# A change to a kernel

A Trainium2 kernel in Tile. Each change is traced through the code before it is run; then its result is given, and at the end why.

## The inputs

From the reference program:

~~~python
D_MODEL = 1024
BATCH = 1
SEQ = 512
DEPTH = 1
HEAD_DIM = 64
DIFF_HEADS = 4
DIFF_QK = 2 * HEAD_DIM
DIFF_V = 2 * HEAD_DIM
DIFF_WIDTH = DIFF_HEADS * DIFF_V
SWA_Q_HEADS = 8
SWA_KV_HEADS = 2
SWA_GROUP = SWA_Q_HEADS // SWA_KV_HEADS
SWA_WIDTH = SWA_Q_HEADS * HEAD_DIM
WINDOW = 128
BLOCK = 128
MIX_WIDTH = DIFF_WIDTH + SWA_WIDTH
N_ATT_HEADS = SWA_Q_HEADS + DIFF_HEADS
COL_DQ = DIFF_HEADS * DIFF_QK
COL_DK = DIFF_HEADS * DIFF_QK
COL_DV = DIFF_HEADS * DIFF_V
COL_SQ = SWA_Q_HEADS * HEAD_DIM
COL_SK = SWA_KV_HEADS * HEAD_DIM
COL_SV = SWA_KV_HEADS * HEAD_DIM
IN_WIDTH = COL_DQ + COL_DK + COL_DV + COL_SQ + COL_SK + COL_SV
SPLITS = (COL_DQ, COL_DQ + COL_DK, COL_DQ + COL_DK + COL_DV, COL_DQ + COL_DK + COL_DV + COL_SQ, COL_DQ + COL_DK + COL_DV + COL_SQ + COL_SK)
PEER_HEADS = 8
N_KEYS = 128
N_EXPERTS = N_KEYS * N_KEYS
PEER_QUERY = 256
PEER_HALF = PEER_QUERY // 2
PEER_TOPK = 16
PEER_CHUNK = 128
LN_EPS = 1e-5
DEEPNORM_ALPHA = (2 * DEPTH) ** 0.25
def setup_inputs(seed: int = 0) -> dict:
    key = jax.random.key(seed)
    ks = jax.random.split(key, 20)
    f32 = jnp.float32
    def nrm(k, shape, s):
        return jax.random.normal(k, shape, f32) * s
    col = jnp.arange(IN_WIDTH)
    is_v = ((col >= SPLITS[1]) & (col < SPLITS[2])) | (col >= SPLITS[4])
    col_scale = jnp.where(is_v, DEEPNORM_BETA, 1.0).astype(f32)
    L, D = DEPTH, D_MODEL
    return {
        "x": nrm(ks[0], (BATCH, SEQ, D), 1.0),
        "c": nrm(ks[1], (BATCH, D), 1.0),
        "w_ada": nrm(ks[2], (L, D, 6 * D), D ** -0.5),
        "b_ada": nrm(ks[3], (L, 6 * D), 0.01),
        "w_in": nrm(ks[4], (L, D, IN_WIDTH), D ** -0.5) * col_scale,
        "lambda_q1": nrm(ks[5], (L, HEAD_DIM), 0.1),
        "lambda_k1": nrm(ks[6], (L, HEAD_DIM), 0.1),
        "lambda_q2": nrm(ks[7], (L, HEAD_DIM), 0.1),
        "lambda_k2": nrm(ks[8], (L, HEAD_DIM), 0.1),
        "subln_g": 1.0 + nrm(ks[9], (L, DIFF_V), 0.02),
        "sinks": nrm(ks[10], (L, SWA_Q_HEADS), 0.5),
        "w_out": nrm(ks[11], (L, MIX_WIDTH, D), MIX_WIDTH ** -0.5 * DEEPNORM_BETA),
        "ln1_g": 1.0 + nrm(ks[12], (L, D), 0.02),
        "ln1_b": nrm(ks[13], (L, D), 0.02),
        "w_pq": nrm(ks[14], (L, D, PEER_HEADS * PEER_QUERY), D ** -0.5),
        "sub_keys": nrm(ks[15], (L, PEER_HEADS, 2, N_KEYS, PEER_HALF), PEER_HALF ** -0.5),
        "u_tab": nrm(ks[16], (L, N_EXPERTS, D), D ** -0.5 * DEEPNORM_BETA),
        "v_tab": nrm(ks[17], (L, N_EXPERTS, D), DEEPNORM_BETA),
        "ln2_g": 1.0 + nrm(ks[18], (L, D), 0.02),
        "ln2_b": nrm(ks[19], (L, D), 0.02),
    }
def setup_inputs(seed=0):
    import zlib
    import numpy as np
    out = dict(_drawn_inputs(seed))
    spreads = {}
    factors = {'b_ada': 4.283,
     'lambda_q1': 8.0,
     'lambda_k1': 3.389,
     'lambda_q2': 4.881,
     'lambda_k2': 6.329,
     'subln_g': 7.271,
     'sinks': 5.878,
     'ln2_g': 2.909,
     'ln2_b': 2.842}
    for name, (base, spread) in spreads.items():
        noise = np.random.default_rng([zlib.crc32(name.encode()), seed]).standard_normal(out[name].shape)
        drawn = base * np.exp(spread * noise) if base else spread * noise
        out[name] = __import__('jax').numpy.asarray(drawn.astype(out[name].dtype))
    for name, factor in factors.items():
        out[name] = (out[name] * factor).astype(out[name].dtype)
    return out
~~~

## The kernel

This version passes the check below. Parts that the changes do not touch are left out, as marked.

~~~python
import math
from contextlib import ExitStack
import numpy as np
import concourse.bass as bass
import concourse.tile as tile
from concourse import mybir
from concourse.masks import make_identity
from concourse._compat import with_exitstack
F32 = mybir.dt.float32
F32R = mybir.dt.float32r
BF = mybir.dt.bfloat16
I32 = mybir.dt.int32
U32 = mybir.dt.uint32
AF = mybir.ActivationFunctionType
OP = mybir.AluOpType
AX = mybir.AxisListType
P = 128
D = 1024
S = 512
NT = S // P
KB = D // P
H = 8
K16 = 16
# ... lines 24 to 40 stand in the diff
    dma = nc.sync.dma_start
    dbg = dbg or {}
    const = ctx.enter_context(tc.tile_pool(name="const", bufs=1))
    stream = ctx.enter_context(tc.tile_pool(name="stream", bufs=1))
    hpool = ctx.enter_context(tc.tile_pool(name="hpool", bufs=1))
    dram = ctx.enter_context(tc.tile_pool(name="dram", bufs=1, space=bass.MemoryType.DRAM))
    ident = const.tile([P, P], F32, name="ident")
    make_identity(nc, ident)
    iota = const.tile([P, P], F32, name="iota")
    mhalf = const.tile([P, 1], F32, name="mhalf")
    nc.vector.memset(mhalf, -0.5)
    modc = const.tile([P, 48], F32, name="modc")
    bada = const.tile([P, 48], F32, name="bada")
# ... lines 54 to 61 stand in the diff
            tc.add_manual_dep(ins.ins, pace[0].ins.name,
                              mybir.DependencyInfo(mybir.DependencyClass.NoSync, mybir.DependencyReason.DATA),
                              reason="spread over the blocks")
    def split(src, shape, eng_hi=None):
        hi = stream.tile(shape, F32R, name="hi", tag="hi", bufs=3)
        lo = stream.tile(shape, F32R, name="lo", tag="lo", bufs=3)
        nc.scalar.copy(hi, src)
        split.last = nc.vector.tensor_sub(lo, src, hi.bitcast(F32))
        return hi, lo
    def load_raw(src, shape):
        raw = stream.tile(shape, F32, name="raw", tag="raw", bufs=3)
        dma(raw, src)
        return raw
    def mm3(ps, lh, ll, rh, rl, first, last):
# ... lines 76 to 96 stand in the diff
    psA = pro.enter_context(tc.tile_pool(name="psA", bufs=8, space=bass.MemoryType.PSUM))
    def bank(shape=None):
        t = psA.tile([P, 512], F32, name="bank", tag="bank", bufs=8)
        return t
    def row_of(pool, cols, name):
        row = pool.tile([P, D], F32, name=name, tag=name)
        for g in range(2):
            ps = bank()
            for i in range(4):
                k = g * 4 + i
                nc.tensor.matmul(ps[:, i * P:(i + 1) * P], cols[:, k:k + 1].to_broadcast([P, P]), ident,
                                 start=True, stop=True)
            nc.scalar.copy(row[:, g * 512:(g + 1) * 512], ps)
        return row
    at_stack = ExitStack()
    mixp = at_stack.enter_context(tc.tile_pool(name="mixp", bufs=1, reuse_waits="tile"))
    mh = mixp.tile([P, KB, S], F32R, name="mh")
    ml = mixp.tile([P, KB, S], F32R, name="ml")
    gp_stack = ExitStack()
    at = gp_stack.enter_context(tc.tile_pool(name="at", bufs=1, reuse_waits="tile"))
    pg = gp_stack.enter_context(tc.tile_pool(name="pg", bufs=1, reuse_waits="tile"))
    csil = pg.tile([P, D], F32, name="csil")
    dma(csil, A["c"].partition_broadcast(P))
    nc.scalar.activation(csil, csil, AF.Silu)
    dma(bada, A["b_ada"])
    scale1 = const.tile([P, KB], F32, name="scale1")
    scale2 = const.tile([P, KB], F32, name="scale2")
    def gemv(which, b):
        n = which * KB + b
        c1 = slice(n, n + 1)
        w = pg.tile([P, D], F32, name="wada", tag="wada", bufs=3)
        dma(w, A["w_adaT"][n])
        junk = pg.tile([P, D], F32, name="junk", tag="junk", bufs=1)
        paced(nc.vector.scalar_tensor_tensor(junk, w, 1.0, csil, op0=OP.mult, op1=OP.mult, accum_out=modc[:, c1]))
        if which in (1, 4):
            sc = scale1 if which == 1 else scale2
            nc.vector.tensor_scalar(sc[:, b:b + 1], modc[:, c1], bada[:, c1], 1.0, op0=OP.add, op1=OP.add)
        else:
            nc.vector.tensor_add(modc[:, c1], modc[:, c1], bada[:, c1])
    def rest_mod():
        for w in (2, 4, 3, 5):
            for b in range(KB):
                gemv(w, b)
                yield
    def cols(which):
        return modc[:, which * KB:(which + 1) * KB]
    def drain(g, n=None):
        i = 0
        while n is None or i < n:
            try:
                next(g)
            except StopIteration:
                return False
            i += 1
        return True
    rest = rest_mod()
    dvn = at.tile([P, NT, 640], F32, name="dvn")
    def proj_T(src, pool, name, tag, bufs):
        hi, lo = split(load_raw(src, [P, KB, P]), [P, KB, P])
        ps = bank()
        for k in range(KB):
            mm3(ps, hi[:, k, :], lo[:, k, :], hh[:, k, :], hl[:, k, :], k == 0, k == KB - 1)
            if k % 2:
                yield
        t = pool.tile([P, S], F32, name=name, tag=tag, bufs=bufs)
        nc.scalar.copy(t, ps)
        return t
    pe_order = ExitStack()
    pe_order.enter_context(tc.manual_schedule(engines={mybir.EngineType.PE}))
    pv = [bank() for _ in range(NT)]
    pt4 = [bank() for _ in range(4)]
    for c in range(4):
        for j in range(2):
# ... lines 170 to 173 left out
            dma(xt, A["xT"][:, k, :])
            if j == 0:
                dv_hl = split(load_raw(A["w_dv"][c], [P, 2, 512]), [P, 2, 512])
                t4_hl = split(load_raw(A["w_k4"][c], [P, 2, 512]), [P, 2, 512])
            nc.vector.tensor_scalar(xt, xt, scale1[:, k:k + 1], modc[:, k:k + 1], op0=OP.mult, op1=OP.add)
            nc.scalar.copy(hh[:, k, :], xt)
            nc.vector.tensor_sub(hl[:, k, :], xt, hh[:, k, :].bitcast(F32))
            for t in range(NT):
# ... lines 182 to 187 left out
    for t in range(4):
        q = at.tile([P, S], F32, name="qk", tag="qk", bufs=6)
        nc.scalar.copy(q, pt4[t])
        qk4.append(q)
    for t in range(NT):
        nc.scalar.copy(dvn[:, t, 0:512], pv[t])
    dma(iota, A["iota"].partition_broadcast(P))
    subg = at.tile([P, P], F32, name="subg")
    dma(subg, A["subln_g"].partition_broadcast(P))
    nc.vector.tensor_scalar_mul(subg, subg, 1.0 - LAM0)
    sink = at.tile([P, 8], F32, name="sink")
    dma(sink, A["sinks"].partition_broadcast(P))
    lv = at.tile([P, 4, 64], F32, name="lv")
    dma(lv, A["lam"].partition_broadcast(P))
    lj = at.tile([P, 64], F32, name="lj")
    ls = at.tile([P, 2], F32, name="ls")
    for i in range(2):
        nc.vector.scalar_tensor_tensor(lj, lv[:, 2 * i, :], 1.0, lv[:, 2 * i + 1, :], op0=OP.mult, op1=OP.mult,
                                       accum_out=ls[:, i:i + 1])
    nc.scalar.activation(ls, ls, AF.Exp)
    nlam = at.tile([P, 1], F32, name="nlam")
    nc.vector.scalar_tensor_tensor(nlam, ls[:, 1:2], -LAM0, ls[:, 0:1], op0=OP.add, op1=OP.subtract)
    def to_mix_T(k, m):
        ps = bank()
        for t in range(NT):
            nc.tensor.transpose(ps[:, t * P:(t + 1) * P], m[:, t, :], ident)
        nc.scalar.copy(mh[:, k, :], ps)
# ... lines 215 to 217 left out
    def diff_a(h, dq, dk):
        bias = at.tile([P, S], F32, name="dbias", tag="dbias", bufs=2)
        dma(bias, A["dbias"][h])
        mx, nmx, z, rz = (small(n, [P, 8]) for n in ("mx", "nmx", "z", "rz"))
        cc = small("cc", [P, NT])
        av = at.tile([P, 10, P], F32, name="a", tag="a", bufs=2)
        for qb in (3, 2, 1, 0):
# ... lines 225 to 227 left out
            for m in range(2):
# ... lines 229 to 233 left out
                pace[0] = nc.vector.tensor_tensor_reduce(s[:, :nk], ps[:, :nk], bias[:, (3 - qb) * P:], op0=OP.add, op1=OP.max,
                                               scale=0.125, scalar=LOWEST, accum_out=mx[:, j:j + 1])
                sm.append(s)
            fill()
            nc.vector.tensor_scalar_mul(nmx[:, hs], mx[:, hs], -1.0)
            for m in range(2):
                j = 2 * qb + m
                nc.scalar.activation(sm[m][:, :nk], sm[m][:, :nk], AF.Exp, bias=nmx[:, j:j + 1],
                                     accum_out=z[:, j:j + 1])
            nc.vector.reciprocal(rz[:, hs], z[:, hs])
            nc.vector.scalar_tensor_tensor(cc[:, qb:qb + 1], z[:, 2 * qb:2 * qb + 1], rz[:, 2 * qb + 1:2 * qb + 2],
                                           nlam, op0=OP.mult, op1=OP.mult)
            o0 = qb * (qb + 1) // 2
            a = av[:, o0:o0 + qb + 1, :].rearrange("p k c -> p (k c)")
            nc.vector.scalar_tensor_tensor(a, sm[1][:, :nk], cc[:, qb:qb + 1], sm[0][:, :nk],
                                           op0=OP.mult, op1=OP.add)
# ... lines 250 to 254 left out
    def diff_b(h, st):
        av, rz = st
        pend = None
        ss = small("ss", [P, NT])
        o = at.tile([P, NT, P], F32, name="o", tag="o", bufs=2)
        po = bank()
        for qb in (3, 2, 1, 0):
# ... lines 262 to 264 left out
            for kb in range(qb + 1):
                nc.tensor.transpose(pt[:, kb * P:(kb + 1) * P], av[:, o0 + kb, :], ident)
            aT = at.tile([P, S], F32, name="aT", tag="aT", bufs=3)
            nc.scalar.copy(aT[:, :nk], pt[:, :nk])
# ... lines 269 to 274 left out
        for qb in range(NT):
            oj = at.tile([P, P], F32, name="oj", tag="oj", bufs=1)
            nc.scalar.activation(o[:, qb, :], po[:, qb * P:(qb + 1) * P], AF.Copy, scale=rz[:, 2 * qb:2 * qb + 1])
            nc.scalar.activation(oj, o[:, qb, :], AF.Square, accum_out=ss[:, qb:qb + 1])
        r = rsqrt_eps(at, ss, NT, 1.0 / P)
        for qb in range(NT):
            nc.vector.scalar_tensor_tensor(o[:, qb, :], o[:, qb, :], r[:, qb:qb + 1], subg, op0=OP.mult, op1=OP.mult)
        return h, o
    def swa_a(j, sq, sk):
        bias = at.tile([P, 2, 256], F32, name="wbias", tag="wbias", bufs=2)
        for g in range(2):
            dma(bias[:, g, :], A["wbias"][j + 4 * g])
        mx, nmx, z, rz, es = (small(n, [P, NT, 2]) for n in ("mx", "nmx", "z", "rz", "es"))
        sk2 = sink[:, j:j + 5:4]
        av = at.tile([P, NT, 2, 256], F32, name="a", tag="a", bufs=2)
        for qb in range(NT):
# ... lines 291 to 293 left out
            pss = [bank() for _ in range(2)]
# ... lines 295 to 299 left out
            for g in range(2):
                pg_ = pss[g][:, :nk]
                pace[0] = nc.vector.tensor_tensor_reduce(s[:, g, :nk], pg_, bias[:, g, 256 - nk:], op0=OP.add, op1=OP.max,
                                               scale=0.125, scalar=LOWEST, accum_out=mx[:, qb, g:g + 1])
# ... lines 304 to 307 left out
            for g in range(2):
                nc.scalar.activation(s[:, g, :nk], s[:, g, :nk], AF.Exp, bias=nmx[:, qb, g:g + 1],
                                     accum_out=z[:, qb, g:g + 1])
        nc.vector.tensor_add(es, nmx, sk2[:, None, :].to_broadcast([P, NT, 2]))
# ... lines 312 to 315 left out
    def swa_av(po, qb, aT):
        k0 = max(qb - 1, 0)
        nkb = qb + 1 - k0
        for g in range(2):
            for kb in range(nkb):
                c0 = qb * P + 64 * g
                nc.tensor.matmul(po[:, c0:c0 + 64], aT[:, g, kb * P:(kb + 1) * P],
                                 dvn[:, k0 + kb, 512 + 64 * g:576 + 64 * g], start=(kb == 0), stop=(kb == nkb - 1))
    def swa_b(j, st):
        av, rz = st
        pend = None
        o = at.tile([P, NT, P], F32, name="o", tag="o", bufs=2)
        po = bank()
        for qb in range(NT):
# ... lines 330 to 333 left out
            for g in range(2):
                for kb in range(nkb):
                    nc.tensor.transpose(pt[:, g * 256 + kb * P:g * 256 + (kb + 1) * P],
                                        av[:, qb, g, kb * P:(kb + 1) * P], ident)
            aT = at.tile([P, 2, 256], F32, name="waT", tag="aT", bufs=3)
            nc.scalar.copy(aT[:, :, :nk], pt.rearrange("p (g c) -> p g c", g=2)[:, :, :nk])
# ... lines 340 to 345 left out
        nc.vector.tensor_tensor(o.rearrange("p t (g e) -> p t g e", g=2),
                                po.rearrange("p (t g e) -> p t g e", t=NT, g=2),
                                rz[:, :, :, None].to_broadcast([P, NT, 2, 64]), op=OP.mult)
# ... lines 349 to 352 left out
    def out_mm(t, ks):
        ts_ = slice(t * P, (t + 1) * P)
        if t not in pw:
            pw[t] = [bank() for _ in range(2)]
        for k in ks:
# ... lines 358 to 360 left out
            yield
    def qk(b):
        return proj_T(A["w_inT"][b], at, "qk", "qk", 6)
    def filler():
        for u in (2, 3):
            q = yield from qk(u)
            k = yield from qk(4 + u)
            proj[u] = (q, k)
        svT = yield from proj_T(A["w_inT"][13], pg, "svT", "svT", 1)
        sk = yield from proj_T(A["w_inT"][12], at, "skp", "skp", 1)
        ps = bank()
        for t in range(NT):
            nc.tensor.transpose(ps[:, t * P:(t + 1) * P], svT[:, t * P:(t + 1) * P], ident)
        nc.scalar.copy(dvn[:, :, 512:640], ps.rearrange("p (t c) -> p t c", t=NT))
        for j in range(4):
            q = yield from qk(8 + j)
# ... lines 377 to 379 left out
    def fill():
        quota[0] += quota[1]
        while quota[0] >= 1.0:
            quota[0] -= 1.0
            if not drain(flow, 1):
                return
    stage_a, stage_b = {}, {}
    per = (5, 5, 7, 10, 5, 4, 4, 0, 0, 0)
    for u in range(10):
        while u < 8 and u not in proj:
            drain(flow, 1)
# ... lines 391 to 398 left out
        drain(rest, 4)
    drain(flow)
    drain(rest)
    gp_stack.close()
    lt = at_stack.enter_context(tc.tile_pool(name="lt", bufs=1, reuse_waits="tile"))
    for k in range(KB):
        raw = load_raw(A["w_out"][k], [P, D])
        hi = lt.tile([P, D], F32R, name=f"wo_h{k}")
        lo = lt.tile([P, D], F32R, name=f"wo_l{k}")
        nc.scalar.copy(hi, raw)
        nc.vector.tensor_sub(lo, raw, hi.bitcast(F32))
        wo.append((hi, lo))
    ln1g = lt.tile([P, D], F32, name="ln1g")
    dma(ln1g, A["ln1_g"].partition_broadcast(P))
    ln1b = lt.tile([P, D], F32, name="ln1b")
    dma(ln1b, A["ln1_b"].partition_broadcast(P))
    lnc = lt.tile([P, 2, KB], F32, name="lnc")
    dma(lnc, A["ln1_c"])
    hs_c = lt.tile([P, 2, KB], F32, name="hs_c")
    nc.vector.tensor_mul(hs_c[:, 0], lnc[:, 0], scale2)
    nc.vector.tensor_mul(hs_c[:, 1], lnc[:, 1], scale2)
    nc.vector.tensor_add(hs_c[:, 1], hs_c[:, 1], cols(3))
    g1row = row_of(lt, cols(2), "g1row")
    h2h = hpool.tile([P, KB, S], F32R, name="h2h", tag="hh")
    h2l = hpool.tile([P, KB, S], F32R, name="h2l", tag="hl")
    def post_ln(t):
        pre = lt.tile([P, D], F32, name="pre", tag="pre", bufs=2)
        xt = lt.tile([P, D], F32, name="xin", tag="xin", bufs=2)
        dma(xt, A["x"][t])
        def half(s, i):
            nc.vector.tensor_mul(pre[:, s], pw[t][i], g1row[:, s])
            nc.vector.scalar_tensor_tensor(pre[:, s], xt[:, s], ALPHA, pre[:, s], op0=OP.mult, op1=OP.add)
        normalize(lt, pre, half)
        return pre, xt
    def post_T(t, pre):
        for g in range(2):
            ps = bank()
            for j in range(4):
                k = 4 * g + j
                nc.tensor.transpose(ps[:, j * P:(j + 1) * P], pre[:, k * P:(k + 1) * P], ident)
            hT = lt.tile([P, 4, P], F32, name="hT", tag="hT", bufs=2)
            for j in range(4):
                k = 4 * g + j
                nc.scalar.activation(hT[:, j, :], ps[:, j * P:(j + 1) * P], AF.Identity,
                                     bias=hs_c[:, 1, k:k + 1], scale=hs_c[:, 0, k:k + 1])
            d = (slice(None), slice(4 * g, 4 * g + 4), slice(t * P, (t + 1) * P))
            nc.scalar.copy(h2h[d], hT)
            nc.vector.tensor_sub(h2l[d], hT, h2h[d].bitcast(F32))
    def post_x(t, pre, x1):
        nc.vector.tensor_mul(x1, pre, ln1g)
        nc.vector.tensor_add(x1, x1, ln1b)
        dma(x1_d[t], x1)
        if "x1" in dbg:
            dma(dbg["x1"][t * P:(t + 1) * P, :], x1)
        if t == 0:
            sc2row = row_of(lt, scale2, "rowtmp")
            h2 = pre
            nc.vector.tensor_mul(h2, x1, sc2row)
            sh2row = row_of(lt, cols(3), "rowtmp")
            nc.vector.tensor_add(h2, h2, sh2row)
            dma(h2_d, h2)
            g2row = row_of(lt, cols(5), "rowtmp")
            dma(g2_d, g2row[0:1, :])
    ln = {}
    drain(out_mm(0, range(KB)))
    ln[0] = post_ln(0)
    drain(out_mm(1, range(KB)))
    post_T(0, ln[0][0])
# ... lines 467 to 476 stand in the diff
    pe_order.close()
# ... lines 478 to 484 stand in the diff
    nc.vector.tensor_copy(lev, iota[:, 0:K16, None].to_broadcast([P, K16, K16]))
    def top16(src, v, ix):
        nc.vector.max(v[:, 0:8], src)
        nc.vector.max_index(ix[:, 0:8], v[:, 0:8], src)
        nc.vector.match_replace(src, v[:, 0:8], src, LOWEST)
        nc.vector.max(v[:, 8:16], src)
        nc.vector.max_index(ix[:, 8:16], v[:, 8:16], src)
    q_stack = ExitStack()
    pq = q_stack.enter_context(tc.tile_pool(name="pq", bufs=1, reuse_waits="tile"))
    skT = pq.tile([P, 16, NKEY], F32, name="skT")
    dma(skT, A["skT"])
    def scores(b, qT):
        ps = bank()
        for t in range(NT):
# ... lines 499 to 505 stand in the diff
        return split(load_raw(A["u_T"][e], [P, KB, P]), [P, KB, P])
# ... lines 507 to 512 stand in the diff
            mm3(ps, hi[:, k, :], lo[:, k, :], h2h[:, k, :], h2l[:, k, :], k == 0, k == KB - 1)
        qT = pq.tile([P, S], F32, name="qT", tag="qT", bufs=3)
        nc.scalar.copy(qT, ps)
        if b >= 14:
            early[b - 14] = u_split(b - 14)
        if prev:
            scores(*prev)
        prev = (b, qT)
# ... lines 521 to 539 stand in the diff
                                v4[:, :, 1, None, 0:8].to_broadcast([P, H, 7, 8]), op=OP.add)
# ... lines 541 to 556 stand in the diff
        nc.vector.tensor_copy(qf, pu)
        nc.vector.tensor_scalar(ex, pf, 72.0, 0.0, op0=OP.subtract, op1=OP.max)
        nc.vector.tensor_add(ab[:, 0], qf, ex)
        nc.vector.scalar_tensor_tensor(ex, qf, 8.0, ex, op0=OP.mult, op1=OP.add)
        nc.vector.tensor_scalar(qf, pf, 16.0, 8.0, op0=OP.is_ge, op1=OP.mult)
# ... lines 562 to 568 stand in the diff
            eq = pool.tile([P, H, K16, K16], BF, name="eq", tag="go", bufs=2)
            nc.vector.tensor_tensor(eq, ab[:, s, :, None, :].to_broadcast([P, H, K16, K16]),
                                    lev[:, None].to_broadcast([P, H, K16, K16]), op=OP.is_equal)
            yield 1.1
            nc.vector.tensor_mul(eq, eq, ixx)
            yield 1.1
            for w in (8, 4, 2):
# ... lines 576 to 720 stand in the diff
        else:
            hi, lo = (b[:, n - NKEY + 4, :] for b in tail[1:])
            nc.scalar.copy(hi, raw)
            nc.vector.tensor_sub(lo, raw, hi.bitcast(F32))
        a = acts.pop(e)
        if a is None:
# ... lines 727 to 742 stand in the diff
            mm3(pacc[t][f], wh[:, ts_], wl[:, ts_], hi[:, fs], lo[:, fs], n == 0, n == NKEY - 1)
    c2 = 0.0
# ... lines 745 to 758 stand in the diff
            g2r, ln2g, ln2b = (fin.tile([P, D], F32, name=nm) for nm in ("g2r", "ln2g", "ln2b"))
            dma(g2r, g2_d[0].partition_broadcast(P))
            dma(ln2g, A["ln2_g"].partition_broadcast(P))
            dma(ln2b, A["ln2_b"].partition_broadcast(P))
# ... lines 763 to 774 stand in the diff
                    nc.vector.scalar_tensor_tensor(pre[t][:, s], xr[t][:, s], ALPHA, pre[t][:, s],
                                                   op0=OP.mult, op1=OP.add)
                normalize(vp, pre[t], half)
                for f in range(2):
                    fs = slice(f * 512, (f + 1) * 512)
                    nc.vector.tensor_mul(pre[t][:, fs], pre[t][:, fs], ln2g[:, fs])
                    nc.vector.tensor_add(pre[t][:, fs], pre[t][:, fs], ln2b[:, fs])
                    dma(out[t][:, fs], pre[t][:, fs])
            finish(0, (acc0[:, 0:512], acc0[:, 512:1024]))
# ... lines 784 to 797 stand in the diff
    x = np.asarray(inp["x"])[0]
    w_in = np.asarray(inp["w_in"])[0]
    arr = {}
    arr["x"] = c(x.reshape(NT, P, D))
    arr["xT"] = c(x.T.reshape(KB, P, S).transpose(1, 0, 2))
    arr["c"] = c(np.asarray(inp["c"])[0])
    arr["w_adaT"] = c(np.asarray(inp["w_ada"])[0].T.reshape(48, P, D))
    arr["b_ada"] = c(np.asarray(inp["b_ada"])[0].reshape(48, P).T)
    def kblk(w):
        n = w.shape[1] // P
        return c(w.reshape(KB, P, n, P).transpose(2, 1, 0, 3))
    qk = [w_in[:, 0:1024]]
    sq = w_in[:, 1536:2048].reshape(D, 2, 4, 64)
    qk.append(sq.transpose(0, 2, 1, 3).reshape(D, 512))
    qk.append(w_in[:, 2048:2304])
    arr["w_inT"] = kblk(np.concatenate(qk, axis=1))
    arr["w_dv"] = c(w_in[:, 1024:1536].reshape(4, 2, P, 512).transpose(0, 2, 1, 3))
    k4 = np.concatenate([qk[0][:, o:o + P] for o in (0, 512, P, 512 + P)], axis=1)
    arr["w_k4"] = c(k4.reshape(4, 2, P, 512).transpose(0, 2, 1, 3))
    arr["lam"] = c(np.concatenate([np.asarray(inp[k])[0] for k in ("lambda_q1", "lambda_k1", "lambda_q2", "lambda_k2")]).reshape(4, 64))
    arr["subln_g"] = c(np.asarray(inp["subln_g"])[0])
    arr["sinks"] = c(np.asarray(inp["sinks"])[0])
    w_out = np.asarray(inp["w_out"])[0]
    swa = w_out[512:].reshape(2, 4, 64, D).transpose(1, 0, 2, 3).reshape(512, D)
    arr["w_out"] = c(np.concatenate([w_out[:512], swa]).reshape(KB, P, D))
    arr["ln1_c"] = c(np.stack([np.asarray(inp[k])[0].reshape(KB, P).T for k in ("ln1_g", "ln1_b")], axis=1))
    for k in ("ln1_g", "ln1_b", "ln2_g", "ln2_b"):
        arr[k] = c(np.asarray(inp[k])[0])
    arr["w_pqT"] = kblk(np.asarray(inp["w_pq"])[0])
    arr["skT"] = c(np.asarray(inp["sub_keys"])[0].reshape(16, NKEY, P).transpose(2, 0, 1))
    u = np.asarray(inp["u_tab"])[0]
    v = np.asarray(inp["v_tab"])[0]
    arr["u_tab"] = c(u)
    arr["v_tab"] = c(v)
    arr["u_T"] = c(u.reshape(NKEY, P, KB, P).transpose(0, 3, 2, 1))
    arr["v_blk"] = c(v.reshape(NKEY, P, D))
    arr["iota"] = np.arange(P, dtype=np.float32)
    slopes = np.exp2((-8.0 * np.arange(1, 13) / 12).astype(np.float32)).astype(np.float32)
    i = np.arange(P)[:, None]
    dist = (384 + i - np.arange(S)[None, :]).astype(np.float32)
    arr["dbias"] = np.stack([np.where(dist >= 0, -s * dist, np.float32(-1e30)) * np.float32(8) for s in slopes[8:]]).astype(np.float32)
    dist = (P + i - np.arange(2 * P)[None, :]).astype(np.float32)
    ok = (dist >= 0) & (dist < 128)
    arr["wbias"] = np.stack([np.where(ok, -s * dist, np.float32(-1e30)) * np.float32(8) for s in slopes[:8]]).astype(np.float32)
    return arr
def build(arrays, dbg_shapes=None):
    import concourse.bacc as _bacc
    nc = _bacc.Bacc("TRN2", target_bir_lowering=False, num_devices=1)
    A = {n: nc.dram_tensor(n, a.shape, mybir.dt.from_np(a.dtype), kind="ExternalInput").ap()
         for n, a in arrays.items()}
    out = nc.dram_tensor("out", (NT, P, D), F32, kind="ExternalOutput").ap()
    dbg = {n: nc.dram_tensor(n, s, F32, kind="ExternalOutput").ap() for n, s in (dbg_shapes or {}).items()}
    with tile.TileContext(nc) as tc:
        layer(tc, A, out, dbg)
    return nc
def kernel(**inputs):
    from concourse.bass_utils import run_bass_kernel_spmd as _run
# ... lines 855 to 857 left out
    return r.results[0]["out"].reshape(1, S, D)
~~~

## The check

Each version is built for the chip and then run in the instruction-level simulator with its race detector on. The run must end, and the outputs must be finite and agree with the reference within bounds. A version can fail by a data race, a semaphore race, a deadlock, NaN or inf, wrong values, a read of memory that it has not written, or a refusal by the build. The simulator fills memory that was never written with NaN and refuses most reads of bytes that still belong to an earlier tile. Tile gives a tile its slot at its first write; tiles of one tag take their slots in the order in which the code first writes them, while other ready work may be reordered; a deadlock over slots is found when the kernel is built.

## Change 1, to the kernel above

~~~diff
--- before.py
+++ after.py
@@ -24,17 +24,15 @@
 NKEY = 128
 DT = NT - 1
 TD = DT * P
-TG = 16
-NTG = TD // TG
 EPS = 1e-5
 ALPHA = 2.0 ** 0.25
 LAM0 = 0.8 - 0.6 * math.exp(-0.0)
 LOWEST = -3.0e38
-NB = 32
-GB = 8
-NS = 24
-GRATE = 1.25
+NB = 40
+GB = 4
 LAST = 6
+GBUF = 6
+ZC = 2048
 @with_exitstack
 def layer(ctx: ExitStack, tc: tile.TileContext, A, out, dbg=None):
     nc = tc.nc
@@ -54,8 +52,16 @@
     x1_d = [dram.tile([P, D], F32, name=f"x1_d{t}") for t in range(NT)]
     h2_d = dram.tile([P, D], F32, name="h2_d")
     g2_d = dram.tile([1, D], F32, name="g2_d")
-    a_d = [dram.tile([P, TD], F32, name=f"a_d{e}") for e in range(NS)]
-    g_d = dram.tile([NTG, P, NKEY, TG], F32, name="g_d")
+    a_d = [dram.tile([P, TD], F32, name=f"a_d{e}") for e in range(NKEY - NB)]
+    g_d = dram.tile([NKEY * P * TD, 1], F32, name="g_d")
+    zeros = const.tile([P, 512], F32, name="zeros")
+    nc.gpsimd.memset(zeros, 0.0)
+    zrows = g_d.rearrange("(p c r) o -> p c (r o)", p=P, r=ZC)
+    zleft = list(range(NKEY * TD // ZC))
+    def clear(n):
+        for c in zleft[:n]:
+            dma(zrows[:, c, :].rearrange("p (k r) -> p k r", r=512), zeros[:, None, :].to_broadcast([P, ZC // 512, 512]))
+        del zleft[:n]
     pace = [None]
     def paced(ins):
         if pace[0] is not None:
@@ -76,21 +82,21 @@
         nc.tensor.matmul(ps, lh, rh, start=first, stop=False)
         nc.tensor.matmul(ps, lh, rl, start=False, stop=False)
         nc.tensor.matmul(ps, ll, rh, start=False, stop=last)
-    def rsqrt_eps(pool, src, n, scale=1.0):
+    def rsqrt_eps(pool, src, n, scale=1.0, m=P):
         v = pool.tile([P, n], F32, name="rs_v", tag="rs_v", bufs=4)
-        nc.vector.tensor_scalar(v, src, scale, EPS, op0=OP.mult, op1=OP.add)
+        nc.vector.tensor_scalar(v[:m], src, scale, EPS, op0=OP.mult, op1=OP.add)
         r = pool.tile([P, n], F32, name="rs_r", tag="rs_r", bufs=4)
-        nc.gpsimd.tensor_tensor(r, v, mhalf.to_broadcast([P, n]), op=OP.pow)
-        return r
-    def normalize(pool, pre, half):
+        nc.gpsimd.tensor_tensor(r[:m], v[:m], mhalf[:m].to_broadcast([m, n]), op=OP.pow)
+        return r[:m]
+    def normalize(pool, pre, half, m=P):
         st = pool.tile([P, 2, 6], F32, name="ln_st", tag="ln_st", bufs=2)
         for i in range(2):
             half(slice(i * 512, (i + 1) * 512), i)
-            nc.vector.bn_stats(st[:, i, :], pre[:, i * 512:(i + 1) * 512])
+            nc.vector.bn_stats(st[:m, i, :], pre[:m, i * 512:(i + 1) * 512])
         mv = pool.tile([P, 2], F32, name="ln_mv", tag="ln_mv", bufs=2)
-        nc.vector.bn_aggr(mv, st)
-        r = rsqrt_eps(pool, mv[:, 1:2], 1)
-        nc.vector.tensor_scalar(pre, pre, mv[:, 0:1], r, op0=OP.subtract, op1=OP.mult)
+        nc.vector.bn_aggr(mv[:m], st[:m])
+        r = rsqrt_eps(pool, mv[:m, 1:2], 1, m=m)
+        nc.vector.tensor_scalar(pre[:m], pre[:m], mv[:m, 0:1], r, op0=OP.subtract, op1=OP.mult)
     hh = hpool.tile([P, KB, S], F32R, name="hh", tag="hh")
     hl = hpool.tile([P, KB, S], F32R, name="hl", tag="hl")
     pro = ExitStack()
@@ -467,10 +473,12 @@
     ln[1] = post_ln(1)
     post_x(0, *ln[0])
     drain(out_mm(2, range(KB)))
+    clear(4)
     post_T(1, ln[1][0])
     post_x(1, *ln[1])
     ln[2] = post_ln(2)
     drain(out_mm(3, range(KB)))
+    clear(4)
     post_T(2, ln[2][0])
     ln[3] = post_ln(3)
     post_T(3, ln[3][0])
@@ -478,7 +486,9 @@
     post_x(2, *ln[2])
     post_x(3, *ln[3])
     at_stack.close()
-    sel = ctx.enter_context(tc.tile_pool(name="sel", bufs=1, reuse_waits="tile"))
+    gath = ctx.enter_context(tc.tile_pool(name="gath", bufs=1, reuse_waits="tile"))
+    sel_stack = ExitStack()
+    sel = sel_stack.enter_context(tc.tile_pool(name="sel", bufs=1, reuse_waits="tile"))
     vals = sel.tile([P, NT, 16, K16], F32, name="vals")
     idxs = sel.tile([P, NT, 16, K16], U32, name="idxs")
     lev = sel.tile([P, K16, K16], BF, name="lev")
@@ -499,7 +509,7 @@
             nc.tensor.matmul(ps[:, t * P:(t + 1) * P], qT[:, t * P:(t + 1) * P], skT[:, b, :], start=True, stop=True)
         so = pq.tile([P, NT, NKEY], F32, name="so", tag="so", bufs=4)
         nc.scalar.copy(so.rearrange("p t n -> p (t n)"), ps)
-        for t in (1, 2, 3, 0):
+        for t in range(NT):
             top16(so[:, t, :], vals[:, t, b, :], idxs[:, t, b, :])
     early = {}
     def u_split(e):
@@ -507,6 +517,7 @@
     prev = None
     for b in range(16):
         raw = load_raw(A["w_pqT"][b], [P, KB, P])
+        clear(1)
         hi, lo = split(raw, [P, KB, P])
         ps = bank()
         for k in range(KB):
@@ -521,19 +532,18 @@
     scores(*prev)
     q_stack.close()
     pro.close()
-    psB = ctx.enter_context(tc.tile_pool(name="psB", bufs=1, space=bass.MemoryType.PSUM, reuse_waits="tile"))
+    psP = ctx.enter_context(tc.tile_pool(name="psP", bufs=1, space=bass.MemoryType.PSUM, reuse_waits="tile"))
     ring_stack = ExitStack()
     ring = ring_stack.enter_context(tc.tile_pool(name="ring", bufs=1, side="right", reuse_waits="tile"))
-    gath = ctx.enter_context(tc.tile_pool(name="gath", bufs=1, reuse_waits="tile"))
     acts = {}
     pace_next = [pace[0]]
-    def accbank():
-        return psB.tile([P, 512], F32, name="acc", tag="acc", bufs=6)
+    g_stack = ExitStack()
+    gp = g_stack.enter_context(tc.tile_pool(name="gp", bufs=1, reuse_waits="tile"))
     def topk(t, pool):
         v4 = vals[:, t].rearrange("p (h two) k -> p h two k", two=2)
-        ixb = sel.tile([P, H, 2, K16], BF, name="ixb", tag="ixb", bufs=1)
+        ixb = pool.tile([P, H, 2, K16], BF, name="ixb", tag="ixb", bufs=1)
         nc.vector.tensor_copy(ixb, idxs[:, t].rearrange("p (h two) k -> p h two k", two=2))
-        cand = sel.tile([P, H, 80], F32, name="cand", tag="cand", bufs=1)
+        cand = pool.tile([P, H, 80], F32, name="cand", tag="cand", bufs=1)
         nc.vector.tensor_tensor(cand[:, :, 0:16], v4[:, :, 0, 0:1].to_broadcast([P, H, 16]), v4[:, :, 1, :], op=OP.add)
         nc.vector.tensor_tensor(cand[:, :, 16:72].rearrange("p h (a b) -> p h a b", b=8),
                                 v4[:, :, 0, 1:8, None].to_broadcast([P, H, 7, 8]),
@@ -541,16 +551,16 @@
         nc.vector.tensor_tensor(cand[:, :, 72:80], v4[:, :, 0, 8:16], v4[:, :, 1, 0:1].to_broadcast([P, H, 8]),
                                 op=OP.add)
         yield 1.1
-        tv = sel.tile([P, H, K16], F32, name="tv", tag="tv", bufs=1)
-        tp = sel.tile([P, H, K16], U32, name="tp", tag="tp", bufs=1)
+        tv = pool.tile([P, H, K16], F32, name="tv", tag="tv", bufs=1)
+        tp = pool.tile([P, H, K16], U32, name="tp", tag="tp", bufs=1)
         for h in range(H):
             top16(cand[:, h, :], tv[:, h, :], tp[:, h, :])
             yield 0.75
-        pf = sel.tile([P, H, K16], F32, name="pf", tag="pf", bufs=1)
-        pu = sel.tile([P, H, K16], U32, name="pu", tag="pu", bufs=1)
-        ex = sel.tile([P, H, K16], F32, name="ex", tag="ex", bufs=1)
-        qf = sel.tile([P, H, K16], F32, name="qf", tag="qf", bufs=1)
-        ab = sel.tile([P, 2, H, K16], BF, name="ab", tag="ab", bufs=1)
+        pf = pool.tile([P, H, K16], F32, name="pf", tag="pf", bufs=1)
+        pu = pool.tile([P, H, K16], U32, name="pu", tag="pu", bufs=1)
+        ex = pool.tile([P, H, K16], F32, name="ex", tag="ex", bufs=1)
+        qf = pool.tile([P, H, K16], F32, name="qf", tag="qf", bufs=1)
+        ab = pool.tile([P, 2, H, K16], BF, name="ab", tag="ab", bufs=1)
         nc.vector.tensor_copy(pf, tp)
         nc.vector.tensor_scalar(pu, pf, 8.0, 8.0, op0=OP.max, op1=OP.subtract)
         nc.vector.tensor_scalar(pu, pu, 3, None, op0=OP.logical_shift_right)
@@ -562,7 +572,7 @@
         nc.vector.tensor_sub(pf, pf, qf)
         nc.vector.tensor_sub(ab[:, 1], pf, ex)
         yield 1.8
-        i01 = sel.tile([P, 2, H, K16], F32, name="i01", tag="i01", bufs=2)
+        i01 = pool.tile([P, 2, H, K16], F32, name="i01", tag="i01", bufs=2)
         for s in range(2):
             ixx = pool.tile([P, H, K16, K16], BF, name="ixx", tag="go", bufs=2)
             nc.scalar.copy(ixx, ixb[:, :, s, :, None].to_broadcast([P, H, K16, K16]))
@@ -576,145 +586,128 @@
                 nc.vector.tensor_add(eq[:, :, 0:w, :], eq[:, :, 0:w, :], eq[:, :, w:2 * w, :])
             nc.vector.tensor_add(i01[:, s], eq[:, :, 0, :], eq[:, :, 1, :])
             yield 1.4
-        g = sel.tile([P, H, K16], F32, name="g", tag="g", bufs=2)
+        g = pool.tile([P, H, K16], F32, name="g", tag="g", bufs=2)
         nc.vector.tensor_sub(g, tv, tv[:, :, 0:1].to_broadcast([P, H, K16]))
         nc.scalar.activation(g, g, AF.Exp)
-        zg = sel.tile([P, H], F32, name="zg", tag="zg", bufs=1)
+        zg = pool.tile([P, H], F32, name="zg", tag="zg", bufs=1)
         nc.vector.tensor_reduce(zg, g, axis=AX.X, op=OP.add)
         nc.vector.reciprocal(zg, zg)
         nc.vector.tensor_mul(g, g, zg[:, :, None].to_broadcast([P, H, K16]))
         yield 1.0
         return i01, g
-    iota8 = sel.tile([P, P, 8], BF, name="iota8")
-    nc.scalar.copy(iota8, iota[:, :, None].to_broadcast([P, P, 8]))
-    def make_g(t, pool):
-        i01, g = best[t]
-        ps = accbank()
-        nc.tensor.transpose(ps[:, 0:P], i01[:, 0].rearrange("p h k -> p (h k)"), ident)
-        nc.tensor.transpose(ps[:, P:2 * P], i01[:, 1].rearrange("p h k -> p (h k)"), ident)
-        nc.tensor.transpose(ps[:, 2 * P:3 * P], g.rearrange("p h k -> p (h k)"), ident)
-        iT = pool.tile([P, 3, P], F32, name="iT", tag="iT", bufs=1)
-        nc.scalar.copy(iT.rearrange("p a t -> p (a t)"), ps[:, :3 * P])
-        iTb = pool.tile([P, P], BF, name="iTb", tag="iTb", bufs=1)
-        nc.scalar.copy(iTb, ps[:, :P])
-        for tg in range(P // TG):
-            stage = pool.tile([P, NKEY, TG], F32, name="stage", tag="stage", bufs=2)
-            for q in range(TG // 8):
-                t0 = tg * TG + q * 8
-                oh0 = pool.tile([P, P, 8], BF, name="oh0", tag="oh0", bufs=2)
-                nc.vector.tensor_tensor(oh0, iTb[:, None, t0:t0 + 8].to_broadcast([P, P, 8]), iota8, op=OP.is_equal)
-                oh1 = pool.tile([P, 8, P], F32, name="oh1", tag="oh1", bufs=2)
-                nc.vector.tensor_tensor(oh1, iT[:, 1, t0:t0 + 8, None].to_broadcast([P, 8, P]),
-                                        iota[:, None, :].to_broadcast([P, 8, P]), op=OP.is_equal)
-                go = pool.tile([P, 8, P], F32, name="go", tag="go", bufs=2)
-                for i in range(8):
-                    nc.scalar.activation(go[:, i, :], oh0[:, :, i], AF.Copy, scale=iT[:, 2, t0 + i:t0 + i + 1])
-                for u in range(2):
-                    ps = accbank()
-                    for i in range(4):
-                        nc.tensor.matmul(ps[:, i * P:(i + 1) * P], oh1[:, 4 * u + i, :], go[:, 4 * u + i, :],
-                                         start=True, stop=True)
-                    w = q * 8 + u * 4
-                    (nc.scalar.copy if u == 0 else nc.vector.tensor_copy)(
-                        stage[:, :, w:w + 4].rearrange("p i t -> p t i"), ps.rearrange("p (t i) -> p t i", t=4))
-                if q < TG // 8 - 1:
-                    yield
-            dma(g_d[(t - 1) * (P // TG) + tg], stage)
-            yield
     best = {}
-    budget = [0.0]
-    def all_topk(pool):
-        for t in (1, 0, 2, 3):
-            best[t] = yield from topk(t, pool)
-    def all_g(pool, tk):
-        for t in range(1, NT):
-            while t not in best:
-                budget[0] -= next(tk, 0.0)
-            yield from make_g(t, pool)
+    lists = {}
     acc0 = gath.tile([P, D], F32, name="acc0")
     h2n = gath.tile([P, D], F32, name="h2n")
     dma(h2n, h2_d)
-    def gather_tile(pool):
-        i01, g = best[0]
-        ef = gath.tile([P, P], F32, name="ef")
-        nc.vector.scalar_tensor_tensor(ef, i01[:, 0].rearrange("p h k -> p (h k)"), float(NKEY),
-                                       i01[:, 1].rearrange("p h k -> p (h k)"), op0=OP.mult, op1=OP.add)
-        ei = gath.tile([P, P], I32, name="ei")
-        nc.vector.tensor_copy(ei, ef)
-        w0 = gath.tile([P, P], F32, name="w0")
-        nc.vector.tensor_copy(w0, g.rearrange("p h k -> p (h k)"))
+    pcol = gath.tile([P, NT], F32, name="pcol")
+    junk = gp.tile([P, P], F32, name="junk")
+    nc.vector.scalar_tensor_tensor(junk, ident, 1.0, iota, op0=OP.mult, op1=OP.mult, accum_out=pcol[:, 1:2])
+    for t in range(2, NT):
+        nc.vector.tensor_scalar_add(pcol[:, t:t + 1], pcol[:, 1:2], float((t - 1) * P))
+    ef = gath.tile([P, P], F32, name="ef")
+    def all_topk(pool):
+        for t in (1, 0, 2, 3):
+            i01, g = yield from topk(t, pool)
+            nc.vector.scalar_tensor_tensor(ef, i01[:, 0].rearrange("p h k -> p (h k)"), float(NKEY),
+                                           i01[:, 1].rearrange("p h k -> p (h k)"), op0=OP.mult, op1=OP.add)
+            gk = gath.tile([P, P], F32, name=f"gk{t}")
+            nc.vector.tensor_copy(gk, g.rearrange("p h k -> p (h k)"))
+            ix = gath.tile([P, P], I32, name=f"ix{t}")
+            if t:
+                nc.vector.tensor_scalar(ef, ef, float(TD), pcol[:, t:t + 1], op0=OP.mult, op1=OP.add)
+            nc.vector.tensor_copy(ix, ef)
+            lists[t] = ix, gk
+            yield 1.0
+    def scatter():
+        done = []
+        for t in range(1, NT):
+            while t not in lists:
+                yield None
+            ix, gk = lists[t]
+            before = []
+            for h in range(H):
+                group = []
+                for k in range(K16):
+                    j = h * K16 + k
+                    ins = nc.gpsimd.indirect_dma_start(
+                        out=g_d, out_offset=bass.IndirectOffsetOnAxis(ap=ix[:, j:j + 1], axis=0),
+                        in_=gk[:, j:j + 1], in_offset=None, compute_op=OP.add)
+                    if done:
+                        tc.declare_no_dep(ins.ins, group="gate", keep=before,
+                                          reason="other tokens, or other experts of the same head")
+                    tc.add_to_no_dep_group("gate", ins.ins)
+                    done.append(ins.ins)
+                    group.append(ins.ins)
+                    yield 1.05
+                before = group
+    def fetch(tab, col):
+        b = gath.tile([P, D], F32, name="gb", tag="gb", bufs=GBUF)
+        nc.gpsimd.indirect_dma_start(out=b, out_offset=None, in_=A[tab],
+                                     in_offset=bass.IndirectOffsetOnAxis(ap=col, axis=0))
+        return b
+    def gather_rows():
+        while 0 not in lists:
+            yield None
+        ei, w0 = lists[0]
         dots = gath.tile([P, P], F32, name="dots")
-        yield 0.6
-        def fetch(tab, j):
-            b = gath.tile([P, D], F32, name="gb", tag="gb", bufs=4)
-            nc.gpsimd.indirect_dma_start(out=b, out_offset=None, in_=A[tab],
-                                         in_offset=bass.IndirectOffsetOnAxis(ap=ei[:, j:j + 1], axis=0))
-            return b
         for j in range(P):
-            b = fetch("u_tab", j)
+            b = fetch("u_tab", ei[:, j:j + 1])
             paced(nc.vector.scalar_tensor_tensor(b, b, 1.0, h2n, op0=OP.mult, op1=OP.mult,
                                                  accum_out=dots[:, j:j + 1]))
             yield 1.25
         nc.scalar.activation(dots, dots, AF.Gelu)
         nc.vector.tensor_mul(w0, w0, dots)
         for j in range(P):
-            b = fetch("v_tab", j)
+            b = fetch("v_tab", ei[:, j:j + 1])
             if j == 0:
                 paced(nc.vector.tensor_scalar_mul(acc0, b, w0[:, 0:1]))
             else:
                 paced(nc.vector.scalar_tensor_tensor(acc0, b, w0[:, j:j + 1], acc0, op0=OP.mult, op1=OP.add))
-            yield 1.2
+            yield 1.25
     def pull(gen, us):
         while us > 0:
             try:
-                us -= next(gen)
+                cost = next(gen)
             except StopIteration:
                 return us
+            if cost is None:
+                return 0.0
+            us -= cost
         return us
     def u_block(e):
         hi, lo = early.pop(e) if e in early else u_split(e)
-        ps = psB.tile([P, TD], F32, name="st", tag="st", bufs=2)
+        ps = psP.tile([P, TD], F32, name="st", tag="st", bufs=2)
         for k in range(KB):
             mm3(ps, hi[:, k, :], lo[:, k, :], h2h[:, k, P:], h2l[:, k, P:], k == 0, k == KB - 1)
         pace[0], pace_next[0] = pace_next[0], split.last
         a = ring.tile([P, TD], F32, name="a_r", tag="a_r", bufs=NB + 1)
         nc.scalar.activation(a, ps, AF.Gelu)
         acts[e] = a
-    def keep(e):
-        if NB <= e < NB + NS:
-            dma(a_d[e - NB], acts[e])
+        if e >= NB:
+            dma(a_d[e - NB], a)
             acts[e] = None
-    g_stack = ExitStack()
-    gp = g_stack.enter_context(tc.tile_pool(name="gp", bufs=1, reuse_waits="tile"))
-    tk = all_topk(gp)
-    gg = all_g(gp, tk)
-    c1 = c2 = 0.0
-    gt = None
-    for e in range(NB + NS):
+    tk, sc, gt = all_topk(gp), scatter(), gather_rows()
+    c0 = c1 = c2 = 0.0
+    for e in range(NKEY):
         u_block(e)
-        keep(e)
-        budget[0] = pull(tk, budget[0] + (1.8 if 1 not in best else 1.8))
-        if 1 in best:
-            c1 += GRATE
-            while c1 >= 1.0:
-                c1 -= 1.0
-                drain(gg, 1)
-        if 0 in best:
-            if gt is None:
-                gt = gather_tile(gp)
-            c2 = pull(gt, c2 + 0.8)
-    drain(gg)
+        c0 = pull(tk, c0 + 2.4)
+        c1 = pull(sc, c1 + 3.4)
+        c2 = pull(gt, c2 + 1.1)
+    pull(tk, 1e9)
+    pull(sc, 1e9)
     g_stack.close()
+    sel_stack.close()
     v_stack = ExitStack()
     vp = v_stack.enter_context(tc.tile_pool(name="vp", bufs=1, reuse_waits="tile"))
-    pacc = [[accbank() for _ in range(2)] for _ in range(DT)]
-    order = list(range(NB)) + list(range(NB + NS, NKEY)) + list(range(NB, NB + NS))
+    pacc = [[psP.tile([P, 512], F32, name=f"pacc{t}{f}") for f in range(2)] for t in range(DT)]
+    g_rows = g_d.rearrange("(e p t) o -> p e (t o)", p=P, t=TD)
     def g_load(e):
-        gl = vp.tile([P, NTG, GB * TG], F32, name="gl", tag="gl", bufs=2)
-        dma(gl, g_d.rearrange("g p i t -> p g (i t)")[:, :, e * TG:(e + GB) * TG])
+        gl = vp.tile([P, GB, TD], F32, name="gl", tag="gl", bufs=2)
+        dma(gl, g_rows[:, e:e + GB, :])
         return gl
     def v_block(n):
-        e = order[n]
+        e = n
         raw = load_raw(A["v_blk"][e], [P, D])
         if n < NKEY - 4:
             hi, lo = split(raw, [P, D])
@@ -727,16 +720,15 @@
             a = vp.tile([P, TD], F32, name="a_b", tag="a_b", bufs=2)
             dma(a, a_d[e - NB])
         w = vp.tile([P, TD], F32, name="w", tag="w", bufs=2)
-        i = e % GB
-        nc.vector.tensor_mul(w.rearrange("p (g t) -> p g t", t=TG), a.rearrange("p (g t) -> p g t", t=TG),
-                             gl[:, :, i * TG:(i + 1) * TG])
+        nc.vector.tensor_mul(w, a, gl[:, e % GB, :])
         wp, nb = (vp, 4) if n < NKEY - 3 else (tail[0], 3)
         wh = wp.tile([P, TD], F32R, name="wh", tag="wh", bufs=nb)
         wl = wp.tile([P, TD], F32R, name="wl", tag="wl", bufs=nb)
         nc.scalar.copy(wh, w)
         pace[0], pace_next[0] = pace_next[0], nc.vector.tensor_sub(wl, w, wh.bitcast(F32))
         return n, hi, lo, wh, wl
-    def v_mm(t, n, hi, lo, wh, wl, halves=(0, 1)):
+    def v_mm(t, blk, halves=(0, 1)):
+        n, hi, lo, wh, wl = blk
         ts_ = slice(t * P, (t + 1) * P)
         for f in halves:
             fs = slice(f * 512, (f + 1) * 512)
@@ -745,14 +737,11 @@
     tail = [None]
     last = []
     for n in range(NKEY):
-        if order[n] % GB == 0:
-            gl = g_load(order[n])
-        if n + NB + NS < NKEY:
-            u_block(n + NB + NS)
-            c2 = pull(gt, c2 + 3.2)
-        else:
-            c2 = pull(gt, c2 + 1.2)
+        if n % GB == 0:
+            gl = g_load(n)
+        c2 = pull(gt, c2 + 2.0)
         if n == NKEY - 16:
+            pull(gt, 1e9)
             ring_stack.close()
             fin = ctx.enter_context(tc.tile_pool(name="fin", bufs=1, side="right", reuse_waits="tile"))
             tail[0] = fin
@@ -763,12 +752,10 @@
             xr = [fin.tile([P, D], F32, name=f"xr{t}") for t in range(NT)]
             for t in range(NT):
                 dma(xr[t], x1_d[t])
-            pre = [h2n] + [fin.tile([P, D], F32, name=f"pre{t}") for t in range(DT)]
+            pre = [h2n] + [fin.tile([P, D], F32, name=f"pre{t}") for t in range(1, NT)]
             hi4 = hpool.tile([P, 4, D], F32R, name="hi4", tag="hh")
             lo4 = hpool.tile([P, 4, D], F32R, name="lo4", tag="hl")
             tail += [hi4, lo4]
-        if n == NKEY - 12:
-            pull(gt, 1e9)
             def finish(t, src):
                 def half(s, f):
                     nc.vector.tensor_mul(pre[t][:, s], src[f], g2r[:, s])
@@ -784,14 +771,14 @@
         blk = v_block(n)
         if n < NKEY - LAST:
             for t in range(DT):
-                v_mm(t, *blk)
+                v_mm(t, blk)
         else:
             last.append(blk)
     for t in range(DT):
         for f in range(2):
             for blk in last:
-                v_mm(t, *blk, halves=(f,))
-        finish(t + 1, pacc[t])
+                v_mm(t, blk, halves=(f,))
+        finish(1 + t, pacc[t])
     v_stack.close()
 def layout(inp):
     c = np.ascontiguousarray
~~~

### Trace

1. Hunks in order.
- Constants: `TG`, `NS` and `GRATE` go; `NB=40`, `GB=4`, `GBUF=6`, `ZC=2048`.
- DRAM: 88 `a_d` tiles, a flat `g_d` of 128·128·384 floats, SBUF `zeros` [128,512], `clear`.
- `rsqrt_eps` and `normalize` gain `m=P`.
- Two `clear(4)` calls; `gath` opens before `sel`, which gets `sel_stack`.
- `top16` order becomes 0..3; `clear(1)` runs per `w_pqT` block.
- `psB` becomes `psP`; `gp` opens earlier; `topk` tiles move from `sel` to `gp`.
- `make_g` goes; `pcol`, `gk{t}`, `ix{t}`, `scatter`, `gather_rows` are new; `pull` accepts `None`; all 128 `u_block` calls run first.
- `pacc` becomes six named tiles; `g_load` reads [128,4,384]; `finish(0)` moves to n=112; `v_mm` takes `blk`.

2. No printed call of `normalize` passes `m`, and it hands only that default on to `rsqrt_eps`, so every `[:m]` spans all 128 partitions and the arithmetic is unchanged.

3. Is all of `g_d` written before it is accumulated into? `zleft` holds 128·384/2048 = 24 chunks. The calls remove 4+4+16·1 = 24: chunks 0–3, 4–7, then 8 at b=0 up to 23 at b=15. Each chunk covers 128×2048 floats, and 24×262144 = 6,291,456, the full size. The source `zeros[:, None, :]` repeats, which the Trainium skill, "DMA: Bandwidth & Descriptors", allows for a source; each destination element is named once. `zeros` is written by the GpSimd memset in SBUF first.

4. Do the scatter indices match the reader? `junk = ident·1.0·iota` summed along the row gives `pcol[p,1] = p`; columns 2 and 3 are p+128 and p+256. Column 0 is never written, and `if t:` keeps it unread. The index is (i0·128+i1)·384 + pcol. Its largest value is 16383·384+383 = 6,291,455, in bounds and below 2^24, so fp32 holds it exactly. `g_rows` is `(e p t)`, giving e=i0, p=i1, t=token among tiles 1–3. `a` is [expert p of block e, tokens `P:`], the layout of `gl[:, e % GB, :]`. At n=0 `gl` holds blocks 0–3, at n=64 blocks 64–67, at n=124 blocks 124–127, so the indices agree. For t=0 `ix0` stays the plain expert number that `u_tab` and `v_tab` need.

5. Can two accumulates meet on one element? The same DMA page warns that indices must be unique within one scatter and that two accumulating DMAs on the same bytes lose an addend unless one waits for the other's semaphore.
- Within one DMA the 128 partitions have different `pcol`, so indices differ modulo 384.
- Within one head the 16 picks are distinct candidate positions, hence distinct (i0,i1) pairs, barring exact fp32 ties.
- Across token tiles the residues lie in 0–127, 128–255 and 256–383, which are disjoint, so `before = []` at h=0 is sound.
- Across heads of one tile collisions are real: 128 picks among 16384 experts give about one repeat per two tokens. For h=1, `keep=before` retains edges to all 16 DMAs of h=0; for h=7, to those of h=6. A DMA of head h is issued only after h−1 completed, and those were issued only after h−2 completed, so the chain orders every pair of heads by completion.

6. Do the dropped edges include the clears or the reads? `declare_no_dep` names group "gate", which holds scatters only; `clear` and `g_load` are never added. The write-after-write edges to the clears and the read-after-write edges of `g_load` are therefore not waived by any printed line. How the builder records several unordered writers of one tile is not printed, and the Trainium skill does not say. The accumulate is issued from GpSimd with SBUF and DRAM operands, both fp32, which is the legal queue for it.

7. Generators. One `topk` plus its tail yields 1.1+8·0.75+1.8+2·3.6+1.0+1.0 = 18.1 in the printed lines; at 2.4 per block `lists[1]` appears near e=7, `lists[0]` near e=15, the last near e=30. Until then `scatter` and `gather_rows` yield `None` and `pull` returns 0.0. The scatter costs 384·1.05 = 403 against about 120·3.4 = 408, and `pull(sc, 1e9)` follows `pull(tk, 1e9)`, so nothing is left untraced before the first `g_load`. `ef` is rewritten per t after `ix{t}` has copied it, an ordinary tracked hazard. `i01` and `g` are read at once, so their two slots free and no gp tile is read after `g_stack.close()`.

8. Ring and spill. Blocks 0–39 hold 40 of the 41 `a_r` slots until the v phase. Block 40 takes the last slot, `dma(a_d[0], a)` reads it, and block 41 reuses it once that DMA ends; block 127 writes `a_d[87]`. That release needs nothing from the v phase, so no cycle forms. `v_block` reads `a_d[e - NB]` for e=40..127, the same tiles. The ring closes at n=112, long after block 39 is consumed.

9. PSUM. `pro.close()` frees `psA`. `st` takes 2 banks (1536 bytes each, padded) and `pacc` six named tiles: 8 banks. Each `pacc` bank holds one group, opened by `n == 0`. The removed `make_g` took its own `accbank` waits and the writes of the old `g_d` with it.

10. SBUF bytes per partition, against about 212,992 usable by the Trainium skill, "SBUF — State Buffer". Base: const 3,552 (with `zeros` 2,048), stream 36,864, hpool 32,768 = 73,184.
- `lt` phase: `mixp` 32,768; `lt` 65,536+8,192+128+4,096+16,384+448+4,096+4,096 = 102,976. Total 208,928, with about 3,900 to spare.
- u phase: `gath` 37,920, `ring` 41·1,536 = 62,976, `sel` 8,704, `gp` 18,464. Total 201,248.
- v phase: `vp` 12,288+3,072+3,072+12,288+448 = 31,168 replaces `sel` and `gp`. Total 205,248.
- `fin` at 50,176 is smaller than the ring it replaces.
The attention total cannot be formed, since tiles of `at` are left out; it grows by 2,048. Pools close last-in-first-out on each side: `gp`, then `sel`, above `gath`.

11. Tail at n=112. `pull(gt, 1e9)` precedes `finish(0)`, so `acc0` has all 128 terms and every read of `h2n` is traced before `pre[0]` overwrites it. `dots` is fully written before the Gelu, and `acc0` is first written at j=0. `hi4` and `lo4` reuse tags `hh` and `hl` after the last `u_block`. `gb` slots are freed by VectorE ops that depend on their own fetch and an earlier `pace[0]`, an edge pointing backwards in trace order. `finish(1 + t, pacc[t])` matches tokens of tile t+1.

12. Weighing. No certain fault appeared in counts, indices, space or slots. The riskiest new access is the accumulating scatter into `g_d`; `keep=before` closes the cross-head collisions and the 24 clears close the unwritten bytes. What remains possible is a race report on `g_d` from the waived edges, then a build refusal of the one-element scatter or of space. The version should pass.

Verdict before the run: it passes the check (chance of passing: 66 in 100).

### Result

The version failed with a data race.

~~~text
RaceCondition: Single-core race (core 0)
READ(g_d_170) without proper synchronization with prior op WRITE(g_d_170) that updates DMASW1_49 to 576, but this READ only waited on DMASW1_49 >= 560. Both are SDMA packets (numbered per (queue, engine) ring, over the whole run, in the order their producers registered them): prior is packet #281 on SWDGE queue 0 (qPoolDynamic) engine 5; current is packet #285 on SWDGE queue 0 (qPoolDynamic) engine 5: same ring (engine 5), but no packet from #281 up to (not including) #285 carries DMB, and a bit on the later packet itself orders nothing before it. Remedy: DMB on the earlier packet (or one betw [cut]
Prior Instruction I-7629 :  PL DMACopy wait:S[DMASW1_49]>=560 out=[dt.float32@g_d_170_set:[[1, 6291456], [1, 1]]] in=[dt.float32@gk2_4750_set+110:[[128, 128], [1, 1]], dt.int32@ix2_4752_set+110:[[128, 128], [1, 1]], R[Pool_last_index_7627]] queue=qPoolDynamic mode=Copy oob_is_err=True cce_op=AluOpType.add single_packet=False ant_dge_precooked=False  update:S[DMASW1_49]+=16
Current Instruction I-7717 :  PL DMACopy wait:S[DMASW5_49]>=560 out=[dt.float32@g_d_170_set:[[1, 6291456], [1, 1]]] in=[dt.float32@gk2_4750_set+115:[[128, 128], [1, 1]], dt.int32@ix2_4752_set+115:[[128, 128], [1, 1]], R[Pool_last_index_7715]] queue=qPoolDynamic mode=Copy oob_is_err=True cce_op=AluOpType.add single_packet=False ant_dge_precooked=False  update:S[DMASW5_49]+=16
~~~

## Trying a fix

Both instructions accumulate into g_d from tile 2's lists. The prior one, I-7629, reads gk2 column 110: head 6, k=14. The current one, I-7717, reads column 115: head 7, k=3. I-7629 raises DMASW1_49 to 576, but only 560 is covered; DMASW5_49>=560 is I-7717's own wait. The remedy text is cut. The two heads can pick one expert for one token, and one ring does not order a later read after an earlier write. keep=before lists column 110, yet its completion is not awaited. Likely the tracker retains only the newest whole-g_d writer, or keep does not match these objects; neither is printed. The repair must make accumulates that can hit the same element complete in order. Removing the added waiver restores the ordinary edges at every head and before g_load; refining keep would rest on the unknown bookkeeping.

~~~diff
--- before.py
+++ after.py
@@ -621,25 +621,15 @@
             yield 1.0
     def scatter():
-        done = []
         for t in range(1, NT):
             while t not in lists:
                 yield None
             ix, gk = lists[t]
-            before = []
             for h in range(H):
-                group = []
                 for k in range(K16):
                     j = h * K16 + k
-                    ins = nc.gpsimd.indirect_dma_start(
+                    nc.gpsimd.indirect_dma_start(
                         out=g_d, out_offset=bass.IndirectOffsetOnAxis(ap=ix[:, j:j + 1], axis=0),
                         in_=gk[:, j:j + 1], in_offset=None, compute_op=OP.add)
-                    if done:
-                        tc.declare_no_dep(ins.ins, group="gate", keep=before,
-                                          reason="other tokens, or other experts of the same head")
-                    tc.add_to_no_dep_group("gate", ins.ins)
-                    done.append(ins.ins)
-                    group.append(ins.ins)
                     yield 1.05
-                before = group
     def fetch(tab, col):
         b = gath.tile([P, D], F32, name="gb", tag="gb", bufs=GBUF)
~~~

Every scatter writes the whole of g_d as far as its access pattern shows, so without the waiver each waits for its predecessor's full count. The chain starts after the 24 clears, and it ends before the g_load reads even if only the newest writer is recorded. Indices, slots and space stay unchanged. The 384 scatters and 256 row gathers share the GpSimd queue, but the gathers read nothing that a scatter writes, nor the scatters anything that a gather writes, so a cycle is unlikely. A later fault in the v phase, hidden until now, is the main risk. Chance of passing: 85 in 100.

The patched version passed the check.

The run confirms that the fully ordered scatters pass; it was not run on a chip. It does not settle which of the two bookkeeping guesses holds. The patch cures the race but orders more than needed: it gives up the overlap within a head and between token tiles, where the elements differ, barring the exact ties of step 5. "restores the ordinary edges at every head and before g_load" overstates: no printed line waived the edges of `g_load`.

## Why change 1 failed

The deciding rule is in the Trainium skill, "DMA: Bandwidth & Descriptors": an accumulating DMA reads its destination and writes it later, so another accumulate on the same bytes must wait for its semaphore or an addend can be lost. By that rule a chip could lose a gate weight on a shared element (not run). Before the change `g_d` was filled by plain copies from `stage`, one region each, with no accumulate and no waived dependency.

The trace in hindsight. Step 5 went wrong: "For h=1, `keep=before` retains edges to all 16 DMAs of h=0; for h=7, to those of h=6." It assumed that all 16 edges existed and would be kept. `keep` is an argument of a call that waives dependencies, and no printed line in `scatter` adds one. The claim that the chain "orders every pair of heads by completion" therefore rested on nothing printed.

Step 6 noted that the recording of several unordered writers is not printed, but step 5 had relied on it already. Step 12 repeated the false closure, though it listed a race on `g_d` as possible.

The collision estimate holds if the picks are taken as evenly spread: 7,168 cross-head pairs over 16,384 experts is 0.44 per token. The other risk named, a build refusal of the scatter or of space, did not occur: the failing version built and ran as far as the race, and the patched version passed.

To carry over. Where an accumulating DMA has dependencies waived with a list of exceptions, check that a completion wait, direct or through a chain of such waits, still stands between it and every earlier access that can hit the same element. An exception to a waiver is not itself such a wait.
